# A change to a kernel

A Trainium2 kernel in raw Bass. Each change is traced through the code before it is run; then its result is given, and at the end why.

## The inputs

From the reference program:

~~~python
D_MODEL = 1024
BATCH = 1
SEQ = 1024
DEPTH = 1
D_MIX = D_MODEL
D_SGU = D_MIX // 2
SGU_GROUPS = 4
SGU_GROUP_DIM = D_SGU // SGU_GROUPS
CHUNK = 128
N_HEADS = 8
HEAD_DIM = (D_MIX - D_SGU) // N_HEADS
N_KV_HEADS = 2
GQA_GROUP = N_HEADS // N_KV_HEADS
ROT_DIM = HEAD_DIM // 4
ROPE_THETA = 500000.0
IDX_HEADS = 8
IDX_DIM = 64
TOPK_MAX = 256
Q_BLOCK = 128
D_FF = 4 * D_MODEL
EPS = 1e-6
COL_SIZES = (D_SGU, D_SGU,
             N_HEADS * HEAD_DIM,
             N_KV_HEADS * HEAD_DIM,
             N_KV_HEADS * HEAD_DIM,
             IDX_HEADS * IDX_DIM,
             IDX_DIM,
             IDX_HEADS)
D_IN = sum(COL_SIZES)
_first_inputs = first_inputs
_narrow_inputs = first_inputs
RWKV_WIDTH = D_MODEL // 2
RWKV_HEAD = 64
RWKV_HEADS = RWKV_WIDTH // RWKV_HEAD
DECAY_LORA = 64
AAA_LORA = 64
GATE_LORA = 128
LNX_EPS = 64e-5
DECAY_SCALE = math.exp(-0.5)
SSM_WIDTH = D_MODEL // 2
SSM_GROUP = 16
SSM_GROUPS = SSM_WIDTH // SSM_GROUP
SSM_STATE = 64
def setup_inputs(seed=0):
    out = dict(first_inputs(seed))
    for name, value in second_inputs(seed + 1).items():
        if name != "x":
            out[name + "_2"] = value
    return out
def setup_inputs(seed=0):
    import zlib
    import numpy as np
    out = dict(_drawn_inputs(seed))
    spreads = {}
    factors = {}
    for name, (base, spread) in spreads.items():
        noise = np.random.default_rng([zlib.crc32(name.encode()), seed]).standard_normal(out[name].shape)
        drawn = base * np.exp(spread * noise) if base else spread * noise
        out[name] = __import__('jax').numpy.asarray(drawn.astype(out[name].dtype))
    for name, factor in factors.items():
        out[name] = (out[name] * factor).astype(out[name].dtype)
    return out
~~~

## The kernel

This version passes the check below. Parts that the changes do not touch are left out, as marked.

~~~python
from contextlib import ExitStack
import numpy as np
import concourse.bass as bass
from concourse import mybir
P = 128
S = 1024
D = 1024
HALF = 512
KT = D // P
NT = S // P
D_SGU = 512
HEADS = 8
HD = 64
# ... lines 14 to 59 left out
class Signal:
    def __init__(self, nc, ctx, name):
        self.sem = nc.alloc_semaphore(name) if ctx is None else ctx.enter_context(nc.semaphore(name))
        self.n = 0
    def at(self, count):
        return self.n + count
class Share:
    def __init__(self, of, base, every=1):
        self.sem, self.of, self.base, self.every = of.sem, of, base, every
    def at(self, count):
        return self.of.n + self.base + self.every * count
class Core:
    def __init__(self, nc, ctx, dram):
        self.nc, self.ctx, self.dram = nc, ctx, dram
# ... lines 74 to 81 left out
        self.setup = self.flag("setup_loaded")
        self.slab_loaded = [self.flag(f"slab_loaded_{i}") for i in range(RING)]
        self.slab_used = self.flag("slab_used")
        self.slab_high = self.flag("slab_high")
        self.slab_split = self.flag("slab_split")
        self.tile_high = self.flag("tile_high")
        self.tile_split = self.flag("tile_split")
        self.part_free = self.flag("part_free")
        self.acc_free = self.flag("acc_free")
        self.posted = self.flag("posted")
        self.sq_ready = self.flag("square_ready")
        self.odd_ready = self.flag("odd_square_ready")
        self.pair_summed = self.flag("square_pair_summed")
        self.sq_used = self.flag("square_used")
        self.root_ready = self.flag("root_ready")
        self.scale_ready = self.flag("scale_ready")
        self.scaled = self.flag("scaled")
        self.act_done = self.flag("act_done")
        self.dve_done = self.flag("dve_done")
        self.pool_done = self.flag("pool_done")
        self.pe_done = self.flag("pe_done")
        self.load_done = self.flag("load_done")
        self.store_done = self.flag("store_done")
    def sbuf(self, ctx, name, shape, dt=F32):
        n = self.names[name] = self.names.get(name, 0) + 1
        return ctx.enter_context(self.nc.sbuf_tensor(name if n == 1 else f"{name}_{n}", shape, dt))
# ... lines 108 to 120 left out
    def flag(self, name):
        if self.passing is None:
            return Signal(self.nc, self.ctx, name)
        self.passing.append(Signal(self.nc, None, name))
        return self.passing[-1]
# ... lines 126 to 135 left out
class Chain:
    def __init__(self, eng, of):
        self.eng, self.of, self.n = eng, of, of.n
    def step(self, ins):
        ins.then_inc(self.of.sem, 1)
        self.n += 1
        return self.n
    def wait(self, n=None):
        self.eng.wait_ge(self.of.sem, self.n if n is None else n)
    def __call__(self, ins):
        self.step(ins)
# ... lines 147 to 161 left out
    K.setup.n = 32
def split(dve, chain, x, high, low):
    sem, value = chain
# ... lines 165 to 184 left out
def dense(nc, K, weights, n_tiles, kg, kt, rhs, width, step, on="scalar", post=None, parts=None, to_split=None,
# ... lines 186 to 189 left out
    spans = [(lo, min(HALF, width - lo)) for lo in range(0, width, HALF)]
# ... lines 191 to 196 left out
    ahead, after = K.turn_of_ring()
# ... lines 198 to 207 left out
    with ExitStack() as ctx:
# ... lines 209 to 266 left out
        def drain(eng):
            def tile(i, j):
# ... lines 269 to 274 left out
                step(eng, acc(j), i * un + j, j % 2).then_inc(K.acc_free.sem, 1)
# ... lines 276 to 325 left out
def rms_norm(nc, K, ctx, src, tiles, out, gain, bias=None, add=None, size=None, eps="eps",
             side=None, store=None):
# ... lines 328 to 433 left out
def opening(nc, K, x, of, cos, sin, room, w_val):
    LATER = 2 * KT
    psum = K.psum
    with ExitStack() as ctx:
# ... lines 438 to 447 left out
        _, after = K.turn_of_ring()
        at = {}
        with nc.Block() as block:
# ... lines 451 to 490 left out
            def _(dve):
                c = Chain(dve, K.dve_done)
                def scale(t):
                    dve.wait_ge(K.root_ready.sem, root0 + 2)
                    c.step(dve.tensor_tensor(out=x[:, t, :], in0=x[:, t, :], in1=root, op=ALU.mult))
# ... lines 496 to 503 left out
                for k in range(KT):
# ... lines 505 to 508 left out
                    else:
                        dve.wait_ge(K.slab_used.sem, used0 + RING + k)
                        ins = dve.scalar_tensor_tensor(out=part, in0=w, scalar=silu_c[:, k:k + 1], in1=part,
# ... lines 512 to 516 left out
                c.step(dve.tensor_tensor(out=K.mod[:, 0:KT], in0=psum[:, 6, 0:KT], in1=K.col("b_ada", 0, KT), op=ALU.add))
# ... lines 518 to 522 left out
                for t in (0, 2, 4, 6, 7):
                    c.step(dve.tensor_scalar(x[:, t, :], x[:, t, :], K.mod[:, 8 + t:9 + t], K.mod[:, t:t + 1],
# ... lines 525 to 558 left out
def rotated_product(nc, K, x, parts, rot, cos, sin, room, val, w_idx, w_val):
# ... lines 560 to 564 left out
    ahead, after = K.turn_of_ring()
    assert ahead
    with ExitStack() as ctx:
# ... lines 568 to 576 left out
        swapped, times_sin, times_cos, rotated = (
            K.flag(n).sem for n in ("rot_swapped", "rot_times_sin", "rot_times_cos", "rotated"))
# ... lines 579 to 582 left out
        with nc.Block() as block:
# ... lines 584 to 646 left out
            def _(dve):
# ... lines 648 to 669 left out
                def add_mod(q):
# ... lines 671 to 675 left out
                    else:
                        dve.wait_ge(mod_added.sem, mod_added.n + q)
                        ins = dve.scalar_tensor_tensor(out=to, in0=slots[q % 4], scalar=weight, in1=to, op0=ALU.mult,
# ... lines 679 to 704 left out
def score_at(b):
    return P * (b * (b + 1) // 2)
SCORED = [7, 6, 5, 4, 3, 2]
SIGNED = 2
HALF_ULP = 2.0 ** -24 * (1 + 2.0 ** -20)
def index_scores(nc, K, rot, w_idx, score, bits):
    QI, KI, BANKS, RELUS = 5, 9, 4, 3
    steps = [(b, h) for b in SCORED for h in range(HEADS)]
    with ExitStack() as ctx:
        relu = K.sbuf(ctx, "relu_scores", [P, RELUS, S])
        scores_ready, relu_done, score_added, causal_done = (
            K.flag(n).sem for n in ("scores_ready", "relu_done", "score_added", "causal_done"))
        psum = K.psum
        def keys(bank, n):
            if n <= HALF:
                return psum[:, bank, 0:n]
            return psum[:, bank:bank + 2, :].rearrange("p b f -> p (b f)")[:, 0:n]
        with nc.Block() as block:
            @block.tensor
            def _(pe):
                for i, (b, h) in enumerate(steps):
                    if i >= BANKS:
                        pe.wait_ge(relu_done, i - BANKS + 1)
                    rows, n = slice((h % 2) * HD, (h % 2 + 1) * HD), (b + 1) * P
                    for lo in range(0, n, HALF):
                        w = min(HALF, n - lo)
                        mm = pe.matmul(psum[:, 2 * (i % BANKS) + lo // HALF, 0:w],
                                       rot[rows, QI + h // 2, b * P:(b + 1) * P], rot[rows, KI, lo:lo + w],
                                       start=True, stop=True)
                    mm.then_inc(scores_ready, 1)
            @block.scalar
            def _(act):
                for i, (b, h) in enumerate(steps):
                    act.wait_ge(scores_ready, i + 1)
                    if i >= RELUS:
                        act.wait_ge(score_added, i - RELUS + 1)
                    n = (b + 1) * P
                    act.activation(relu[:, i % RELUS, 0:n], keys(2 * (i % BANKS), n), ACT.Relu, scale=HD ** -0.5) \
                        .then_inc(relu_done, 1)
            @block.vector
            def _(dve):
                for i, (b, h) in enumerate(steps):
                    n = (b + 1) * P
                    s, w = score[:, score_at(b):score_at(b) + n], w_idx[:, b, h:h + 1]
                    dve.wait_ge(relu_done, i + 1)
                    if h == 0:
                        ins = dve.tensor_scalar(s, relu[:, i % RELUS, 0:n], w, None, op0=ALU.mult)
                    else:
                        dve.wait_ge(score_added, i)
                        ins = dve.scalar_tensor_tensor(out=s, in0=relu[:, i % RELUS, 0:n], scalar=w, in1=s,
                                                       op0=ALU.mult, op1=ALU.add)
                    ins.then_inc(score_added, 1)
            @block.gpsimd
            def _(pool):
                for bit in range(31):
                    pool.memset(bits[:, 0, bit:bit + 1], (2 << bit) - 1)
                    pool.memset(bits[:, 1, bit:bit + 1], 1 << bit)
                pool.memset(score[:, 0:score_at(2)], 0.0).then_inc(causal_done, 1)
                pool.wait_ge(causal_done, 1)
                for b in (0, 1):
                    own = score[:, score_at(b) + b * P:score_at(b + 1)]
                    pool.affine_select(out=own, in_=own, pattern=[[-1, P]], compare_op=ALU.is_ge, fill=NEVER,
                                       base=0, channel_multiplier=1).then_inc(causal_done, 1)
                for a, b in enumerate(SCORED):
                    pool.wait_ge(score_added, HEADS * (a + 1))
                    own = score[:, score_at(b) + b * P:score_at(b + 1)]
                    pool.affine_select(out=own, in_=own, pattern=[[-1, P]], compare_op=ALU.is_ge, fill=FAR,
                                       base=0, channel_multiplier=1).then_inc(causal_done, 1)
# ... lines 773 to 778 stand in the diff
    assert ahead
    with ExitStack() as ctx:
        def ints(name, shape):
            return K.sbuf(ctx, name, shape, I32)
        w_high = K.sbuf(ctx, "weight_high", [P, 2, KT * P], F32R)
        w_low = K.sbuf(ctx, "weight_low", [P, 2, KT * P], F32R)
        above = K.sbuf(ctx, "above", [P, 2, S], mybir.dt.uint8)
        signs = K.sbuf(ctx, "signs", [P, SIGNED, S], mybir.dt.bfloat16)
        count = K.sbuf(ctx, "count", [P, TILES])
        below = K.sbuf(ctx, "below_zero", [P, TILES])
        most, side, grow = (K.sbuf(ctx, n, [P, SIGNED]) for n in ("most_less", "side", "to_next"))
        take, sign, test, top = (ints(n, [P, TILES]) for n in ("bit_taken", "sign_bits", "test_bits", "top_bit"))
        step = ints("step_bits", [P, 31, TILES])
# ... lines 792 to 806 stand in the diff
            def _(sp):
                sp.dma_start(w[:], K.dram["w_spatial"]).then_inc(K.load_done.sem, 16)
                sp.dma_start(bias[:], K.dram["b_spatial"].broadcast_to([P, 4, P])).then_inc(K.load_done.sem, 16)
                for s in range(RING, slabs):
                    sp.wait_ge(K.slab_used.sem, used0 + s + 1)
                    sp.dma_start(K.ring[:, s % RING, :], K.dram["w_u"][s - RING]) \
                        .then_inc(K.slab_loaded[s % RING].sem, 16)
                prefetch(sp, K, after, used0, slabs)
            @block.tensor
            def _(pe):
                for s in range(RING):
                    pe.wait_ge(slab_split, s + 1)
                    for kk in range(PER):
                        k, cols = s * PER + kk, slice(kk * D_SGU, (kk + 1) * D_SGU)
                        for n in range(NT):
                            at = slice(n * P, (n + 1) * P)
                            for m, (x, v) in enumerate(((high, w_high), (high, w_low), (low, w_high))):
                                mm = pe.matmul(K.psum[:, n, :], x[:, k, at], v[:, s % 2, cols],
                                               start=(k == 0 and m == 0), stop=(k == KT - 1 and m == 2))
                    mm.then_inc(K.slab_used.sem, 1)
                def sum_mod():
                    pe.wait_ge(token_gelued, NT)
                    for n in range(4):
                        for t in range(KT):
                            mm = pe.matmul(K.psum[:, 7, n * KT + t:n * KT + t + 1], zu[:, n, t * P:(t + 1) * P],
                                           K.const("ones")[:, 0:1], start=True, stop=True)
                    mm.then_inc(K.pe_done.sem, 1)
                for t in range(4):
                    s = RING + t
                    if t == 1:
                        sum_mod()
                    pe.wait_ge(slab_split, s + 1)
                    pe.wait_ge(token_gelued, 2 * t + 2)
                    if t == 3:
                        pe.wait_ge(mod_made.sem, mod_made.n + 1)
                    for k in range(KT):
                        at = slice(k * P, (k + 1) * P)
                        for m, (v, x) in enumerate(((w_high, high), (w_high, low), (w_low, high))):
                            for h in range(2):
                                mm = pe.matmul(K.psum[:, 2 * t + h, :], v[:, s % 2, at],
                                               x[:, k, h * HALF:(h + 1) * HALF],
                                               start=(k == 0 and m == 0), stop=(k == KT - 1 and m == 2))
                    mm.then_inc(K.slab_used.sem, 1)
                pe.wait_ge(mask_made, 1)
                pe.wait_ge(normed, NT)
                for m in range(8):
                    g, h = m // 2, m % 2
                    pe.wait_ge(gate_gelued, m // 2 + 1)
                    for q in range(4):
                        mm = pe.matmul(K.psum[:, m, q * P:(q + 1) * P], zv[:, h * 4 + q, g * P:(g + 1) * P], w[:, g, :],
                                       start=True, stop=True)
                    mm.then_inc(mix_ready, 1)
            @block.scalar
            def _(act):
                def split_high(s):
                    slot = s % RING
                    if s >= 2:
                        act.wait_ge(K.slab_used.sem, used0 + RING + s - 1)
                    act.wait_ge(K.slab_loaded[slot].sem, loaded0[slot] + 16 * (s // RING + 1))
                    act.activation(w_high[:, s % 2, :], K.ring[:, slot, :], ACT.Copy).then_inc(slab_high, 1)
                def gelu_gate(t):
                    act.wait_ge(K.slab_used.sem, used0 + RING + RING + t + 1)
                    act.wait_ge(K.pe_done.sem, pe0 + 1)
                    act.activation(zu[:, t, :], K.psum[:, 2 * t:2 * t + 2, :].rearrange("p b f -> p (b f)"),
                                   ACT.Gelu_apprx_tanh).then_inc(gate_gelued, 1)
                def square(n):
                    act.wait_ge(token_gelued, n + 1)
                    if n:
                        act.wait_ge(squared, n)
                    for g in range(4):
                        ins = act.activation(scrap[:, g * P:(g + 1) * P], zv[:, n, g * P:(g + 1) * P], ACT.Square,
                                             accum_out=ms[:, n, g:g + 1])
                    ins.then_inc(squared, 1)
                def gelu(n):
                    act.activation(zv[:, n, :], K.psum[:, n, :], ACT.Gelu_apprx_tanh).then_inc(token_gelued, 1)
                def scale(n):
                    for g in range(4):
                        z = zv[:, n, g * P:(g + 1) * P]
                        ins = act.activation(z, z, ACT.Copy, scale=ms[:, n, g:g + 1])
                    ins.then_inc(normed, 1)
                def count_signs(i):
                    act.wait_ge(test_made, i + 1)
                    for j in range(SIGNED):
                        b = SCORED[j]
                        if i:
                            act.wait_ge(signs_counted, SIGNED * (i - 1) + j + 1)
                        act.activation(signs[:, j, 0:(b + 1) * P], score[:, score_at(b):score_at(b + 1)], ACT.Sign,
                                       scale=side[:, j:j + 1], bias=test[:, j:j + 1].bitcast(F32),
                                       accum_out=count[:, j:j + 1]).then_inc(signs_counted, 1)
                split_high(0)
                split_high(1)
                for i in range(31):
                    count_signs(i)
                    if i == 1:
                        split_high(2)
                    if i == 4:
                        split_high(3)
                    if i == 6:
                        split_high(4)
                    if i == 8:
                        act.wait_ge(K.slab_used.sem, used0 + RING + RING)
                        for n in range(4):
                            gelu(n)
                    if i == 9:
                        for n in range(4, NT):
                            gelu(n)
                    if i == 10:
                        split_high(5)
                    if 10 <= i < 18:
                        square(i - 10)
                    if i in (14, 17):
                        gelu_gate((i - 14) // 3)
                    if i in (15, 18):
                        split_high(6 + (i - 15) // 3)
                    if i == 18:
                        act.wait_ge(squared, NT)
                        act.activation(ms[:], ms[:], ACT.Sqrt, scale=1.0 / P, bias=K.col("eps")).then_inc(root_made, 1)
                    if 20 <= i < 24:
                        if i == 20:
                            act.wait_ge(inverted, 1)
                        scale(2 * (i - 20))
                        scale(2 * (i - 20) + 1)
                    if i in (24, 25):
# ... lines 930 to 935 stand in the diff
                for m in range(8):
                    g, h = m // 2, m % 2
                    pool.wait_ge(mix_biased, m + 1)
                    pool.tensor_tensor(out=zu[:, g, h * HALF:(h + 1) * HALF], in0=mixed[:, m % 4, :],
                                       in1=zu[:, g, h * HALF:(h + 1) * HALF], op=ALU.mult).then_inc(K.pool_done.sem, 1)
            @block.vector
            def _(dve):
                c = Chain(dve, K.dve_done)
                def split_low(s):
                    dve.wait_ge(slab_high, high0 + s + 1)
                    dve.tensor_tensor(out=w_low[:, s % 2, :], in0=K.ring[:, s % RING, :],
                                      in1=w_high[:, s % 2, :].bitcast(F32), op=ALU.subtract).then_inc(slab_split, 1)
                def add_bias(m):
                    g = m // 2
                    dve.wait_ge(mix_ready, m + 1)
                    if m >= 4:
                        dve.wait_ge(K.pool_done.sem, pool0 + m - 3)
                    dve.scalar_tensor_tensor(
                        out=mixed[:, m % 4, :].rearrange("p (n t) -> p n t", n=4),
                        in0=K.psum[:, m, :].rearrange("p (n t) -> p n t", n=4), scalar=K.col("g_sgu_v", g),
                        in1=bias[:, g:g + 1, :].broadcast_to([P, 4, P]), op0=ALU.mult, op1=ALU.add) \
                        .then_inc(mix_biased, 1)
                counted = [0, 0]
                def keys(j):
                    b = SCORED[j]
                    return score[:, score_at(b):score_at(b + 1)]
                def count_above(j, limit, op=ALU.is_ge):
                    if counted[j % 2]:
                        c.wait(counted[j % 2])
                    counted[j % 2] = c.step(dve.tensor_scalar(
# ... lines 966 to 976 stand in the diff
                                                           in1=found[:, cols], op0=ALU.logical_shift_left,
                                                           op1=ALU.bitwise_or))
                def next_test(cols, bit, added):
                    c.wait(added)
                    return c.step(dve.tensor_tensor(out=test[:, cols], in0=found[:, cols], in1=step[:, bit, cols],
                                                    op=ALU.bitwise_or))
                def add_mod_bias():
                    dve.wait_ge(K.pe_done.sem, pe0 + 1)
                    c(dve.tensor_tensor(out=K.mod[:, 16:48], in0=K.psum[:, 7, 0:32], in1=K.col("b_ada", 16, 32),
                                        op=ALU.add))
                    dve.scalar_tensor_tensor(out=K.mod[:, 32:40], in0=K.mod[:, 32:40], scalar=1.0,
                                             in1=K.col("g_pre_ffn", 0, 8), op0=ALU.add, op1=ALU.mult)
                    for first, gain in ((16, "g_post_mix"), (40, "g_post_ffn")):
                        ins = dve.tensor_tensor(out=K.mod[:, first:first + 8], in0=K.mod[:, first:first + 8],
                                                in1=K.col(gain, 0, 8), op=ALU.mult)
                    ins.then_inc(mod_made.sem, 1)
                split_low(0)
                split_low(1)
                for j in range(TILES):
                    count_above(j, 0.0)
                c.wait()
                c(dve.tensor_scalar(below[:], count[:], TOPK - 0.5, None, op0=ALU.is_lt))
                c(dve.tensor_copy(take[:], below[:]))
                c(dve.tensor_scalar(sign[:], take[:], 31, 31, op0=ALU.logical_shift_left, op1=ALU.arith_shift_right))
                c.step(dve.tensor_scalar(side[:], below[:, theirs], 2.0, -1.0, op0=ALU.mult, op1=ALU.add))
                for j in range(SIGNED):
                    limit = (SCORED[j] + 1) * P - 2 * TOPK + 1.0
                    c.step(dve.tensor_scalar(most[:, j:j + 1], below[:, j:j + 1], -2.0 * limit - 0.5, limit, op0=ALU.mult,
                                             op1=ALU.add))
                c(dve.tensor_scalar(top[:], sign[:], -(1 << 31), None, op0=ALU.bitwise_and))
                c.step(dve.tensor_copy(found[:, ours], top[:, ours]))
                c.step(dve.memset(found[:, theirs], 0))
                wide = [P, 31, TILES]
                c(dve.tensor_tensor(out=step[:], in0=bits[:, 0, :].unsqueeze(2).broadcast_to(wide),
# ... lines 1011 to 1022 stand in the diff
                        add_mod_bias()
                    if i == 20:
                        dve.wait_ge(root_made, 1)
                        dve.reciprocal(ms[:], ms[:]).then_inc(inverted, 1)
# ... lines 1027 to 1033 stand in the diff
                    theirs_taken = c.step(dve.tensor_tensor(out=take[:, theirs], in0=count[:, theirs], in1=most[:],
                                                            op=ALU.is_le))
                    added = add_bit(ours, bit, taken)
                    theirs_added = add_bit(theirs, bit, theirs_taken)
                    if bit:
                        tested = next_test(ours, bit - 1, added)
                        next_test(theirs, bit - 1, theirs_added)
                        c.wait()
                        dve.sem_inc(test_made, 1)
                c.wait()
                add_bias(6)
                add_bias(7)
                c(dve.tensor_tensor(out=found[:, theirs], in0=found[:, theirs], in1=top[:, theirs], op=ALU.bitwise_or))
                for j in range(SIGNED):
                    count_above(j, found[:, j:j + 1].bitcast(F32), ALU.is_gt)
                c(dve.scalar_tensor_tensor(out=grow[:], in0=found[:, theirs].bitcast(F32), scalar=-HALF_ULP, in1=side[:],
                                           op0=ALU.mult, op1=ALU.mult))
                c(dve.scalar_tensor_tensor(out=grow[:], in0=count[:, theirs], scalar=TOPK - 0.5, in1=grow[:],
                                           op0=ALU.is_ge, op1=ALU.mult))
                c(dve.tensor_tensor(out=found[:, theirs].bitcast(F32), in0=found[:, theirs].bitcast(F32), in1=grow[:],
                                    op=ALU.add))
                K.dve_done.n = c.n
    K.slab_high.n += slabs
    K.load_done.n += 32
    K.pool_done.n += 8
    K.pe_done.n += 1
    mod_made.n += 1
    K.slab_used.n += slabs
    for f in K.slab_loaded:
        f.n += 32
def attend(nc, K, rot, val, never, found, out, gated):
    Q, KK = 0, 4
    LOGITS, TURNED, VALUES = 0, 4, 6
    COPIES, SUMS = 4, 4
    order = SCORED + [1, 0]
    steps = [(b, u) for b in order for u in range(HEADS)]
    pairs = len(steps) // 2
    banks = [(i, half) for i, (b, _) in enumerate(steps) for half in range(1 if b < 4 else 2)]
    bank_of = {step: n for n, step in enumerate(banks)}
    last_bank = [max(n for n, (of, _) in enumerate(banks) if of == i) for i in range(len(steps))]
    with ExitStack() as ctx:
        logit = rot[:, 5:5 + COPIES, :]
        above = K.sbuf(ctx, "above", [P, S], mybir.dt.uint8)
        equal, rank = K.sbuf(ctx, "equal", [P, S]), K.sbuf(ctx, "rank", [P, S])
        count, need = K.sbuf(ctx, "count", [P, 1]), K.sbuf(ctx, "ties_needed", [P, 1])
        turned = K.sbuf(ctx, "p_turned_sbuf", [P, 2, NT, 2, 4, P])
        low = K.sbuf(ctx, "minus_max", [P, 2, HEADS])
        total = K.sbuf(ctx, "exp_sum", [P, SUMS, HEADS])
        y_t = K.sbuf(ctx, "y_by_feature", [P, 2, HALF])
        y = K.sbuf(ctx, "y_by_token", [P, 2, HEADS, HD])
        scrap = K.sbuf(ctx, "square_out", [P, HEADS * HD])
        ms = K.sbuf(ctx, "mean_square", [P, 2])
        power = K.sbuf(ctx, "power", [P, 1])
        (logits_ready, logits_masked, exp_done, p_turned, p_copied_even, p_copied_odd, pv_ready, y_evicted, y_by_token,
         sum_inverted, y_made, y_squared, mean_made, inverted, y_scaled, y_turned, y_stored, power_set) = (K.flag(n).sem for n in (
             "logits_ready", "logits_masked", "exp_done", "p_turned", "p_copied_even", "p_copied_odd", "pv_ready",
             "y_evicted", "y_by_token", "sum_inverted", "y_made", "y_squared", "y_mean_made", "y_inverted", "y_scaled",
             "y_turned", "y_stored", "power_set"))
        psum = K.psum
        p_copied = (p_copied_even, p_copied_odd)
        gated_squares = turned[:, 1].rearrange("p k g j t -> p (k g j t)").rearrange("p (t s) -> p t s", s=S)
        gated_root = rot[:, 9, :]
        gated_squared, gated_summed, gated_rooted, gated_normed = K.sq_ready, K.sq_used, K.root_ready, K.scaled
        def keys(bank, n):
            if n <= HALF:
                return psum[:, bank, 0:n]
            return psum[:, bank:bank + 2, :].rearrange("p b f -> p (b f)")[:, 0:n]
        def wait_copied(eng, n):
            eng.wait_ge(p_copied[n % 2], n // 2 + 1)
        def turned_bank(n):
            i, half = banks[n]
            b, u = steps[i]
            k, width = 4 * half, min(4, b + 1 - 4 * half)
            return (turned[:, (i // HEADS) % 2, k:k + width, u % 2, u // 2, :],
                    psum[:, TURNED + n % 2, 0:width * P].rearrange("p (k t) -> p k t", t=P))
# ... lines 1109 to 1117 left out
        with nc.Block() as block:
# ... lines 1119 to 1207 left out
            def _(act):
                def exponentials(i):
# ... lines 1210 to 1214 left out
                    act.activation(logit[:, i % COPIES, 0:n], logit[:, i % COPIES, 0:n], ACT.Exp, scale=-1.0,
                                   bias=low[:, a % 2, u:u + 1], accum_out=total[:, a % SUMS, u:u + 1]) \
# ... lines 1217 to 1220 left out
                def mean_square(a):
# ... lines 1222 to 1224 left out
                    act.activation(scrap[:], y[:, a % 2].rearrange("p h d -> p (h d)"), ACT.Square,
                                   accum_out=ms[:, a % 2:a % 2 + 1]).then_inc(y_squared, 1)
# ... lines 1227 to 1229 left out
                act.activation(gated_root, psum[:, VALUES:VALUES + 2, :].rearrange("p b f -> p (b f)"), ACT.Ln,
                               scale=1.0 / D_SGU, bias=K.col("eps")).then_inc(gated_rooted.sem, 1)
# ... lines 1232 to 1245 left out
            def _(dve):
                c = Chain(dve, K.dve_done)
                selected = []
                def select(j, part):
                    s, n = never[:, score_at(SCORED[j]):score_at(SCORED[j] + 1)], (SCORED[j] + 1) * P
                    found_j, same, at = found[:, j:j + 1].bitcast(F32), equal[:, 0:n], rank[:, 0:n]
                    if part == 0:
                        c(dve.tensor_scalar(above[:, 0:n], s, found_j, None, op0=ALU.is_gt, op1=ALU.add,
                                            accum_out=count[:]))
                    if part == 1:
                        c(dve.tensor_scalar(same, s, found_j, None, op0=ALU.is_equal))
                    if part == 2:
                        c(dve.tensor_scalar(need[:], count[:], -1.0, float(TOPK), op0=ALU.mult, op1=ALU.add))
# ... lines 1259 to 1268 left out
                def mask(i):
                    b, u = steps[i]
                    a, n = i // HEADS, (b + 1) * P
                    if u == 0 and a < len(SCORED):
# ... lines 1273 to 1276 left out
                    dve.tensor_tensor_reduce(out=logit[:, i % COPIES, 0:n], in0=keys(LOGITS + 2 * (i % 2), n),
                                             in1=never[:, score_at(b):score_at(b + 1)], scale=-HD ** -0.5,
                                             scalar=3.0e38, op0=ALU.add, op1=ALU.min,
                                             accum_out=low[:, a % 2, u:u + 1]).then_inc(logits_masked, 1)
# ... lines 1281 to 1312 left out
                for i in range(len(steps) + 18):
                    if i < len(steps):
                        mask(i)
                    if i // HEADS + 1 < len(SCORED):
# ... lines 1317 to 1334 left out
def mix_and_ffn(nc, K, x_twin, room_twin, hid_twin, weights, x_from, w_up, w_down, gain, bias, first, x_dram, kept, out=None):
# ... lines 1336 to 1338 left out
    ahead, after = K.turn_of_ring()
# ... lines 1340 to 1380 left out
    with ExitStack() as ctx:
# ... lines 1382 to 1450 left out
        def wait(eng, of, count):
            eng.wait_ge(of.sem, of.at(count))
# ... lines 1453 to 1471 left out
        def wait_taken(eng, j):
            who, count = takers[j]
            wait(eng, {"PE": sq_summed, "DVE": acc_added, "POOL": pool_added}[who], count)
# ... lines 1475 to 1490 left out
        with nc.Block() as block:
# ... lines 1492 to 1650 left out
            def _(pe):
# ... lines 1652 to 1676 left out
                def sum_acc(bank, of, count):
                    wait(pe, acc_added, count)
# ... lines 1679 to 1799 left out
            def _(act):
# ... lines 1801 to 1839 left out
                def square_x(group, h, t, count, first_tile=0):
                    act.wait_ge(added.sem, added0 + count)
# ... lines 1842 to 1873 left out
                def round_term(of, count):
                    if count:
                        wait(act, t_made, count)
# ... lines 1877 to 1913 left out
                def square_hidden(at, count, signal):
                    wait(act, relu_done, count)
# ... lines 1916 to 2016 left out
                for i in range(PAIRS):
                    if i:
                        count = relu_21(i - 1)
                        if i + 1 < PAIRS:
                            wait(act, relu_done, count)
                            seed(i + 1)
                        square_hidden(tiles(records[(i - 1) % 2], 6), count, h21_made)
# ... lines 2024 to 2130 left out
            def _(dve):
# ... lines 2132 to 2142 left out
                def wait_root(count):
                    wait(dve, root_made, count)
# ... lines 2145 to 2148 left out
                def step(ins):
                    made[0] += 1
                    ins.then_inc(tmp_made.sem, 1)
                def add_scaled(h, t, of, column, count, tmp, root_o, op=ALU.add):
                    wait_read()
                    step(dve.scalar_tensor_tensor(out=tmp, in0=of, scalar=K.mod[:, column + t:column + t + 1],
# ... lines 2155 to 2158 left out
                    last_read[:] = [added, added0 - added.n + count + 1]
# ... lines 2160 to 2201 left out
                def rest_of_first_h(k):
# ... lines 2203 to 2205 left out
                    if bias is None:
                        ins = dve.tensor_tensor(out=low, in0=of, in1=high, op=ALU.subtract)
                    else:
                        ins = dve.scalar_tensor_tensor(out=low, in0=of, scalar=bias(k), in1=high, op0=ALU.add, op1=ALU.subtract)
# ... lines 2210 to 2214 left out
                def make_term(of, a, b, sign=None):
                    if sign is None:
                        ins = dve.tensor_tensor(out=wide(of[2]), in0=a, in1=b, op=ALU.subtract)
                    else:
                        ins = dve.scalar_tensor_tensor(out=wide(of[2]), in0=a, scalar=-1.0, in1=b, op0=ALU.mult, op1=ALU.subtract)
                    ins.then_inc(t_made.sem, 1)
                def rest_of_term(of, count):
                    wait(dve, t_rounded, count)
# ... lines 2223 to 2287 left out
                def add_early(h, t, of, count, op=ALU.add):
                    wait(dve, y_kept, count)
# ... lines 2290 to 2298 left out
                def add_second(h, t, count):
                    add_scaled(h, t, output_of(h, t), 40, count, tmp_down, root_o_down, ALU.add if t < OUTS else ALU.subtract)
# ... lines 2301 to 2525 left out
def shift_and_features(nc, K, normed, h, parts, parts_dram, decay_dram, gate_dram, mag, s5_dram):
# ... lines 2527 to 2536 left out
    ahead, after = K.turn_of_ring()
# ... lines 2538 to 2556 left out
    with ExitStack() as ctx:
# ... lines 2558 to 2625 left out
        with nc.Block() as block:
            @block.vector
            def _(dve):
                c = Chain(dve, K.dve_done)
                def done(event, ins):
                    assert c.step(ins) == dve_at[event]
# ... lines 2632 to 2657 left out
                    done(("before", j, g), dve.tensor_tensor(out=tmp[:, g, :], in0=run[:, g, :], in1=rate[:, g, :],
                                                             op=ALU.subtract))
# ... lines 2660 to 2767 left out
                def inputs_to_state(o):
# ... lines 2769 to 2773 left out
                    c.step(dve.tensor_tensor(out=win[:, o], in0=spread(x, B), in1=powers(0, B), op=ALU.mult))
# ... lines 2775 to 2777 left out
                def state_to_outputs(o):
# ... lines 2779 to 2781 left out
                    c.step(dve.tensor_tensor(out=q[:, o], in0=spread(x, PW), in1=powers(0, PW), op=ALU.mult))
# ... lines 2783 to 2966 left out
            def _(pe):
# ... lines 2968 to 2983 left out
                def gate_lora(j, g):
# ... lines 2985 to 2987 left out
                    c.step(pe.matmul(psum[:, bank, :], up[:, 1, j * P:(j + 1) * P], zm[:, 4, at(g)], start=True, stop=True))
                def rates(j, g):
# ... lines 2990 to 2993 left out
                    c.step(pe.matmul(psum[:, 5, :], up[64:128, 0, cols], zm[64:128, 0, at(g)], start=True, stop=True))
                def sums(j, g):
# ... lines 2996 to 2998 left out
                    c.step(pe.matmul(psum[:, 6 + g, :], K.const("head_ones"), norm[:, g, :], start=True, stop=True))
                def bonus_sums(j, g):
                    pe.wait_ge(dve_sem, dve_at["rk", j, g])
                    c.step(pe.matmul(psum[:, 6 + g, :], K.const("head_ones"), e0[:, g, :], start=True, stop=True))
# ... lines 3003 to 3047 left out
            def _(act):
                c = Chain(act, K.act_done)
                def done(event, ins):
                    assert c.step(ins) == act_at[event]
# ... lines 3052 to 3086 left out
                    act.wait_ge(dve_sem, dve_at["before", j, g])
# ... lines 3088 to 3167 left out
def rwkv_chunks(nc, K, parts_dram, con, decay, y, bonus, gate, room, more_room, u_tokens, u_dram):
    H, LEVELS = HEADS, 4
    with ExitStack() as ctx:
        def buf(name, shape):
            return K.sbuf(ctx, name, list(shape))
        def signals(*names):
            return [K.flag(n).sem for n in names]
# ... lines 3175 to 3230 left out
        with nc.Block() as block:
# ... lines 3232 to 3568 left out
            def _(dve):
# ... lines 3570 to 3579 left out
                def mask_low(n):
                    dve.wait_ge(low_ready, n + 1)
                    for odd in range(2):
                        ins = dve.tensor_tensor(
# ... lines 3584 to 3619 left out
                def make_rho(n):
                    dve.wait_ge(rho_ready, n + 1)
                    for c in range(2):
                        ins = dve.tensor_tensor(out=rho[:, c], in0=bank_heads(4 + c)[:, 0:WT, :],
                                                in1=parts[:, n % 2, RHO, :, c * CH:(c + 1) * CH], op=ALU.add)
                    ins.then_inc(rho_made, 1)
                def make_y(n):
                    dve.wait_ge(inside_copied, 2 * n + 2)
                    dve.wait_ge(y_ready, n + 1)
                    for c in range(2):
                        at = y[:, :, n * P + c * CH:n * P + (c + 1) * CH]
                        ins = dve.tensor_tensor(out=at, in0=bank_heads(5)[:, c * WT:(c + 1) * WT, :], in1=at, op=ALU.add)
# ... lines 3632 to 3636 left out
                def norm(n):
# ... lines 3638 to 3642 left out
                    for j in range(WT):
                        ins = dve.scalar_tensor_tensor(out=at[:, j, :], in0=at[:, j, :], scalar=K.col("lnx_w", j),
# ... lines 3645 to 3693 left out
            def _(pool):
# ... lines 3695 to 3709 left out
                def decays(n):
                    if n:
                        pool.wait_ge(m_made, n)
                    for c in range(2):
                        ins = pool.tensor_tensor(
# ... lines 3715 to 3740 left out
    ahead, after = K.turn_of_ring()
# ... lines 3742 to 3815 left out
    ahead, after = K.turn_of_ring()
# ... lines 3817 to 3902 left out
def ssm_blocks(nc, K, s5, u, y):
# ... lines 3904 to 3906 left out
    with ExitStack() as ctx:
# ... lines 3908 to 3913 left out
        (u_turned, u_copied, v_ready, out_ready, out_copied, y_turned, y_made) = (K.flag(n).sem for n in (
# ... lines 3915 to 3919 left out
        with nc.Block() as block:
            @block.vector
            def _(dve):
                c = Chain(dve, K.dve_done)
                for b in range(2):
                    ready = c.step(dve.memset(x[:, b, :, :, 0:1], 0.0))
                for four in range(QUADS):
# ... lines 3927 to 3930 left out
                    for m, (v, e) in enumerate(((v_re, er), (v_im, ei), (v_im, er), (v_re, ei))):
                        if four:
                            c.wait(at["states", four - 1])
                        c.step(dve.tensor_tensor(out=t[:, m], in0=v, in1=e, op=ALU.mult))
                    at["turned", four] = c.n
                    c.wait(c.n - 2)
                    c.step(dve.tensor_tensor(out=t[:, 0], in0=t[:, 0], in1=t[:, 1], op=ALU.add))
                    c.wait(c.n - 1)
                    c.step(dve.tensor_tensor(out=t[:, 2], in0=t[:, 2], in1=t[:, 3], op=ALU.subtract))
                    for o in range(2):
                        c.wait(at["turned", four] + 1 + o)
                        for i in range(4):
                            s = 4 * four + i
                            c.step(dve.tensor_tensor_scan(run[:, o, i, :], mag[:, s:s + 1].broadcast_to([P, P]),
# ... lines 3945 to 3950 left out
                    for m, (r, e) in enumerate(((r_re, e_re), (r_im, e_im), (r_re, e_im), (r_im, e_re))):
                        c.step(dve.tensor_tensor(out=t[:, m, :, 1:P], in0=r, in1=e, op=ALU.mult))
                    for o, op in ((0, ALU.subtract), (1, ALU.add)):
                        c.wait(c.n - 2 + o)
                        c.step(dve.tensor_tensor(out=x[:, four % 2, o, :, 1:P], in0=t[:, 2 * o, :, 1:P],
# ... lines 3956 to 4048 left out
def combine(nc, K, ya, yb, ys, gate, gate_dram):
    dram = K.dram
    with ExitStack() as ctx:
        stage = K.sbuf(ctx, "sigmoid", [P, 2, 2, HALF])
        gated, mixed = K.flag("glu_gated"), K.flag("glu_mixed")
# ... lines 4054 to 4056 left out
        def mix(dve, t, j):
# ... lines 4058 to 4062 left out
            dve.tensor_tensor(out=tile, in0=tile, in1=stage[:, j], op=ALU.mult).then_inc(mixed.sem, 1)
            dve.wait_ge(mixed.sem, t + 1)
# ... lines 4065 to 4071 left out
def build(nc, dram):
    with ExitStack() as ctx:
        K = Core(nc, ctx, dram)
        full, narrow = KT * P, WT * P
        K.ring_order = [
            (dram["w_ada"], full), (dram["w_rot"], full), (dram["w_v"], full),
            (dram["w_out"], full), ([dram["w_shift"][t] for t in SHIFT_ORDER], full), (dram["w_u2"], full),
            (dram["w_rwkv_proj"], narrow), (dram["w_glu"][0:KT], narrow), (dram["w_glu"][KT:2 * KT], narrow),
            (dram["w_out2"], full),
        ]
        load_setup(nc, K)
        K.passing = []
        x_t = dram["x"].rearrange("(t p) s -> p t s", p=P)
        merged, merged_operand = K.twin(ctx, "merged", [P, KT, S])
        with ExitStack() as proj:
# ... lines 4087 to 4089 left out
            score = K.sbuf(proj, "score", [P, score_at(NT)])
            bits = K.sbuf(proj, "bit_table", [P, 2, 31], I32)
            found = K.sbuf(proj, "found_bits", [P, len(SCORED)], I32)
            zu = merged[:, 0:4, :]
            zv = merged[:, 4:8, :].rearrange("p t (a f) -> p (t a) f", f=D_SGU)
            with ExitStack() as inner:
                parts = K.pair(inner, "h", [P, KT, S])
                with ExitStack() as angles:
# ... lines 4098 to 4101 left out
                    rotated_product(nc, K, merged, parts, rot, cos, sin, score, val, w_idx, w_val)
                index_scores(nc, K, rot, w_idx, score, bits)
                select_and_gate(nc, K, parts, zu, zv, score, bits, rot, found)
            attend(nc, K, rot, val, score, found, merged[:, 4:8, :], merged[:, 0:4, :])
# ... lines 4106 to 4186 left out
def lay_out(x):
    w_in, q0 = x["w_in"][0], 2 * D_SGU
# ... lines 4189 to 4210 left out
    out = {
        "cols": cols, "consts": shape_constants(), "x": np.ascontiguousarray(x["x"][0].T),
        "positions": x["positions"], "w_ada": x["w_ada"][0].reshape(KT, P, 6, D).transpose(2, 0, 1, 3).reshape(6 * KT, P, D), "w_u": slabs(w_in[:, 0:512], KT),
        "w_rot": slabs(w_rot, KT), "w_v": k_slabs(w_in[:, 512:1024], D_SGU),
# ... lines 4215 to 4271 left out
~~~

## The check

Each version is built for the chip and then run in the instruction-level simulator with its race detector on. The run must end, and the outputs must be finite and agree with the reference within bounds. A version can fail by a data race, a semaphore race, a deadlock, NaN or inf, wrong values, a read of memory that it has not written, or a refusal by the build. The simulator fills memory that was never written with NaN and refuses most reads of bytes that still belong to an earlier tile.

## Change 1, to the kernel above

~~~diff
--- before.py
+++ after.py
@@ -773,6 +773,8 @@
 def select_and_gate(nc, K, parts, zu, zv, score, bits, rot, found):
     high, low = parts
     PER, TILES = 2, len(SCORED)
+    NARROW, FOLDS = TILES - 1, 4
+    LEFT = (SCORED[NARROW] + 1) * P >> (FOLDS - 1)
     ours, theirs = slice(SIGNED, TILES), slice(0, SIGNED)
     slabs = 2 * RING
     ahead, after = K.turn_of_ring()
@@ -792,15 +794,16 @@
         w = K.sbuf(ctx, "w_spatial", [P, 4, P])
         bias = K.sbuf(ctx, "b_spatial", [P, 4, P])
         ms = K.sbuf(ctx, "mean_squares", [P, NT, 4])
-        scrap = K.sbuf(ctx, "square_out", [P, D_SGU])
+        marks = K.sbuf(ctx, "marks", [P, (SCORED[NARROW] + 1) * P])[:]
         mixed = rot[:, 7:9, :].rearrange("p o (b f) -> p (o b) f", b=2)
+        scrap = mixed[:, 0, :]
         used0, loaded0, load0 = K.slab_used.n, [f.n for f in K.slab_loaded], K.load_done.n
         pool0, pe0 = K.pool_done.n, K.pe_done.n
         mod_made = K.shared_flag("mod_added")
         (slab_split, token_gelued, gate_gelued, squared, root_made, inverted, normed, mask_made, mix_ready,
-         mix_biased, test_made, signs_counted) = (K.flag(n).sem for n in (
+         mix_biased, test_made, signs_counted, narrow_folded) = (K.flag(n).sem for n in (
              "gate_slab_split", "token_gelued", "gate_gelued", "gate_squared", "gate_root",
-             "gate_inverted", "gate_normed", "gate_mask_made", "mix_ready", "mix_biased", "test_made", "signs_counted"))
+             "gate_inverted", "gate_normed", "gate_mask_made", "mix_ready", "mix_biased", "test_made", "signs_counted", "narrow_folded"))
         slab_high, high0 = K.slab_high.sem, K.slab_high.n
         with nc.Block() as block:
             @block.sync
@@ -930,6 +933,18 @@
                         gelu_gate(i - 22)
             @block.gpsimd
             def _(pool):
+                def fold_narrow(i):
+                    b = SCORED[NARROW]
+                    pool.wait_ge(test_made, i + 1)
+                    pool.tensor_scalar(marks, score[:, score_at(b):score_at(b + 1)], test[:, NARROW:NARROW + 1].bitcast(F32),
+                                       None, op0=ALU.is_ge).then_inc(narrow_folded, 1)
+                    for n in range(1, FOLDS):
+                        width = (b + 1) * P >> n
+                        pool.wait_ge(narrow_folded, FOLDS * i + n)
+                        pool.tensor_tensor(out=marks[:, 0:width], in0=marks[:, 0:width], in1=marks[:, width:2 * width],
+                                           op=ALU.add).then_inc(narrow_folded, 1)
+                for i in range(31):
+                    fold_narrow(i)
                 pool.wait_ge(K.load_done.sem, load0 + 32)
                 pool.tensor_tensor(out=w[:], in0=w[:], in1=K.const("t_ge_s").unsqueeze(1).broadcast_to([P, 4, P]),
                                    op=ALU.mult).then_inc(mask_made, 1)
@@ -966,11 +981,17 @@
                         above[:, j % 2, 0:(SCORED[j] + 1) * P], keys(j), limit, None, op0=op, op1=ALU.add,
                         accum_out=count[:, j:j + 1]))
                     return counted[j % 2]
-                def count_tests(done):
+                def count_tests(i, done):
                     c.wait(done)
-                    for j in range(SIGNED, TILES):
-                        done = count_above(j, test[:, j:j + 1].bitcast(F32))
-                    return done
+                    for j in range(SIGNED, NARROW):
+                        count_above(j, test[:, j:j + 1].bitcast(F32))
+                def count_folded(i):
+                    dve.wait_ge(narrow_folded, FOLDS * (i + 1))
+                    c.wait(counted[NARROW % 2])
+                    counted[NARROW % 2] = c.step(dve.tensor_scalar(
+                        above[:, NARROW % 2, 0:LEFT], marks[:, 0:LEFT], 1.0, None, op0=ALU.mult, op1=ALU.add,
+                        accum_out=count[:, NARROW:NARROW + 1]))
+                    return counted[NARROW % 2]
                 def add_bit(cols, bit, taken):
                     c.wait(taken)
                     return c.step(dve.scalar_tensor_tensor(out=found[:, cols], in0=take[:, cols], scalar=bit,
@@ -1011,12 +1032,12 @@
                                     in1=sign[:].unsqueeze(1).broadcast_to(wide), op=ALU.bitwise_and))
                 c(dve.tensor_tensor(out=step[:], in0=step[:], in1=bits[:, 1, :].unsqueeze(2).broadcast_to(wide),
                                     op=ALU.bitwise_xor))
-                c.wait(next_test(theirs, 30, c.n))
+                tested = next_test(ours, 30, c.n)
+                c.wait(next_test(theirs, 30, tested))
                 dve.sem_inc(test_made, 1)
-                tested = next_test(ours, 30, c.n)
                 for i in range(31):
                     bit = 30 - i
-                    all_counted = count_tests(tested)
+                    count_tests(i, tested)
                     if i in (2, 5, 7, 11, 16, 19):
                         split_low(2 + (2, 5, 7, 11, 16, 19).index(i))
                     if i == 18:
@@ -1027,7 +1048,7 @@
                     if i in (28, 29, 30):
                         add_bias(2 * (i - 28))
                         add_bias(2 * (i - 28) + 1)
-                    c.wait(all_counted)
+                    c.wait(count_folded(i))
                     taken = c.step(dve.scalar_tensor_tensor(out=take[:, ours], in0=count[:, ours], scalar=TOPK - 0.5,
                                                             in1=below[:, ours], op0=ALU.is_ge, op1=ALU.not_equal))
                     dve.wait_ge(signs_counted, SIGNED * (i + 1))
~~~

### Trace

1. The hunks, in order.
 - Constants: `TILES` = 6, so `NARROW` = 5 and `FOLDS` = 4. `SCORED[5]` = 2, so `LEFT` = 384 >> 3 = 48.
 - Buffers: `marks` [128, 384] is new. `scrap` moves from its own 512 columns to `mixed[:, 0, :]`, that is, into `rot[:, 7]`.
 - Semaphores: `narrow_folded` is added.
 - Pool: `fold_narrow(i)` runs for 31 trips, placed ahead of the wait on `load_done` and the mask multiply that raises `mask_made`.
 - Vector: `count_tests` now counts j = 2, 3, 4. `count_folded` counts tile 5 from `marks[:, 0:48]`.
 - Vector setup: `next_test(ours, 30)` moves ahead of the first `sem_inc(test_made, 1)`.
 - Vector loop: `c.wait(all_counted)` becomes `c.wait(count_folded(i))`.

2. Fold arithmetic. The comparison fills `marks[:, 0:384]` from `score[:, score_at(2):score_at(3)]`, which is 768 - 384 = 384 columns. The folds use widths 192, 96 and 48, with in1 at 192:384, 96:192 and 48:96. Every read column was written in the same trip. The last 48 columns hold integers up to 8, so the uint8 `above` output holds them, and the accumulator sums at most 384. The count is exact.

3. Values of `narrow_folded`. In trip 0 the comparison raises it to 1. The folds wait for 1, 2, 3 and raise it to 2, 3, 4. The vector side waits for 4. In trip 15 the comparison gives 61, the folds end at 64, and the wait is for 64. In trip 30 the range is 121 to 124, with a wait for 124. Only pool increments it, and each of its instructions waits for the previous one, so no other increment can meet these waits.

4. Could trip i + 1 overwrite `marks` while the vector engine still reads it? The comparison waits `test_made` ≥ i + 2. That increment follows `c.wait()`, which comes after `c.wait(count_folded(i))`. The read is therefore complete, and the buffer is safe.

5. Does pool read `test[:, 5:6]` after it is written? At setup, `tested = next_test(ours, 30, c.n)` is followed by `c.wait(next_test(theirs, 30, tested))`, and only then `sem_inc`. In the loop, `next_test(ours, ...)` precedes `c.wait()` and `dve.sem_inc(test_made, 1)`. The next overwrite comes after the wait for 4(i + 1), which follows pool's read. The moved line is needed and is correct.

6. `above` and `count`. `count_tests` uses slots 0, 1, 0. `count_folded` uses slot 1 and waits `counted[1]`, left by j = 3. The next trip's j = 3 waits the value that `count_folded` stored. `taken` reads `count[:, 2:6]` after a wait on the last of those chain steps, whose value requires all the earlier increments. This closes.

7. Operand legality. The pool operands `marks`, `score` and `test` are all SBUF, so the rule that GpSimd cannot touch PSUM is kept. A [P, 1] fp32 pointer is used for the comparison. The Trainium skill does not list which comparison ops pool takes in a tensor_scalar, so a little doubt stays there. Space falls: 1536 B replaces 2048 B per partition.

8. Does `scrap` collide with `mixed`? The squares write columns of `mixed[:, 0, :]` at i = 10 to 17. `add_bias(0)` writes the same bytes after `mix_ready` ≥ 1. That needs `pe.wait_ge(normed, NT)`, which comes from `scale`, reached only after `act.wait_ge(squared, NT)` at i = 18. Each square after the first waits `squared` ≥ n. The accesses are ordered.

9. Pool's order now matters. `mask_made` has one producer:
 `pool.tensor_tensor(out=w[:], ...).then_inc(mask_made, 1)`, which stands after `for i in range(31): fold_narrow(i)`. Pool's waits are taken in program order, so it must pass `pool.wait_ge(test_made, i + 1)` for i = 30, a wait for 31, before it makes the mask. Who needs the mask? The PE does: `pe.wait_ge(mask_made, 1)` stands in front of all eight mixing groups, the only increments of `mix_ready`. And the vector engine needs `mix_ready`: `dve.wait_ge(mix_ready, m + 1)` in `add_bias(m)`. The question is whether any `add_bias` runs before `test_made` can reach 31.

10. `test_made` by hand. Setup gives 1. The end of trip i gives i + 2 while `bit` is non-zero. The end of trip 0 gives 2, of trip 15 gives 17, of trip 27 gives 29. The end of trip 28 would give 30, and of trip 29 would give 31.
 The vector loop holds `if i in (28, 29, 30): add_bias(2 * (i - 28))`, placed before `c.wait(count_folded(i))`.
 On entering trip 28, `test_made` is 29. Pool can run `fold_narrow(28)`, which waits for 29, and then stops at `fold_narrow(29)`, which waits for 30. The vector engine runs `count_tests(28, ...)` and then `add_bias(0)`, where it waits `mix_ready` ≥ 1. The PE is held at `mask_made` ≥ 1. Pool can reach that instruction only after 31 arrives on `test_made`, and the vector engine cannot issue even the 30th increment from inside `add_bias(0)`.

11. Could anything else break the cycle? ACT does not increment `test_made`, `mask_made` or `mix_ready`. Its own `count_signs(29)` waits for `test_made` ≥ 30 and stops too. The two vector sites of `sem_inc(test_made, 1)` are setup and the end of the loop body. Nothing printed offers another mask producer. The cycle is closed: vector waits on PE, PE on pool, pool on vector. It does not depend on timing. In the code before the change the mask multiply was pool's first instruction and waited only for the two loads, so trip 28 could go through.

12. Do other waits hang earlier? At i = 18 `add_mod_bias` waits `pe_done`, which comes from `sum_mod` after eight gelus, and those need no pool work. At i = 20 `root_made` comes from ACT at i = 18. The split at i = 19 needs slab 7, raised by `split_high(7)` on ACT at i = 18. None passes through pool, so trips 0 to 27 proceed.

13. Weighing. The new sharing of `marks`, `test`, `above` and `scrap` is ordered, and the fold sum is right. The remaining build doubt is pool's comparison op, which is small. The circular wait in trip 28 is met on every schedule, before any output can be compared. The forecast is a deadlock: vector in `add_bias(0)`, PE at `mask_made`, pool at `test_made` ≥ 30.

Verdict before the run: it deadlocks (chance of passing: 2 in 100).

### Result

The version deadlocked.

~~~text
DeadlockException: Deadlock detected!
simulate(): machine quiescent with 19 timeline(s) still parked — deadlock:
  core 0 I-2310: parked on SemWait { wait: SyncWait { sync_type: semaphore, id: 148, ant_name: Some("gate_mask_made"), wait_mode: sem_ge_imm, wait_value: Some(1), wait_reg: None }, receive_overhead_ns: 12 }
  core 0 I-2621: parked on SemWait { wait: SyncWait { sync_type: semaphore, id: 151, ant_name: Some("test_made"), wait_mode: sem_ge_imm, wait_value: Some(30), wait_reg: None }, receive_overhead_ns: 4 }
  core 0 I-2865: parked on SemWait { wait: SyncWait { sync_type: semaphore, id: 151, ant_name: Some("test_made"), wait_mode: sem_ge_imm, wait_value: Some(30), wait_reg: None }, receive_overhead_ns: 35 }
[cut]
~~~

## Trying a fix

Steps 9 to 11 found this fault. The message parks one timeline on `gate_mask_made` at 1 and two on `test_made` at 30, then is cut. The mask multiply must precede `fold_narrow(29)`; standing first on pool, it needs only the loads.

~~~diff
--- before.py
+++ after.py
@@ -944,9 +944,9 @@
                         pool.tensor_tensor(out=marks[:, 0:width], in0=marks[:, 0:width], in1=marks[:, width:2 * width],
                                            op=ALU.add).then_inc(narrow_folded, 1)
-                for i in range(31):
-                    fold_narrow(i)
                 pool.wait_ge(K.load_done.sem, load0 + 32)
                 pool.tensor_tensor(out=w[:], in0=w[:], in1=K.const("t_ge_s").unsqueeze(1).broadcast_to([P, 4, P]),
                                    op=ALU.mult).then_inc(mask_made, 1)
+                for i in range(31):
+                    fold_narrow(i)
                 for m in range(8):
                     g, h = m // 2, m % 2
~~~

The mask no longer depends on `test_made`, so `add_bias(0)` can pass in trip 28. In trip 30 `add_bias(4)` waits for pool's first multiply, which now stands behind `fold_narrow(30)`. That fold needs `test_made` at 31, raised at the end of trip 29, so no second cycle forms. No buffer or count changes. A race or a value error that the deadlock hid is the remaining risk, and the traced order speaks against it. Chance of passing: 92 in 100.

The patched version passed the check.

The pass confirms that the cycle is gone and that no race or wrong value stood behind it in the simulator; the patched version was not run on a chip. The patch cures the fault and keeps every fold. It gives up folds that start before the two loads land; any place before `fold_narrow(29)` would do. "Now stands behind" is false: the first mixing multiply already followed `fold_narrow(30)` in the failing version.

## Why change 1 failed

The deciding rule comes from the code's waits: each engine takes its own in program order, so a producer placed behind a wait cannot help to meet that wait. Before the change the mask multiply stood ahead of all other pool work and needed the two loads alone. The Trainium skill's page on debugging hangs names unsatisfiable semaphore waits as a cause, so a chip would hang too (not run).

The trace in hindsight. The forecast was right, by the real cause. Steps 9 and 10 decided it, and they hold. Step 12 is wrong where it says that the gelus need no pool work and that none of its waits passes through pool. ACT reaches those gelus, the square root and `split_high(7)` only behind `count_signs(i)`, which waits on `test_made`, and from trip 0 on the vector engine raises `test_made` only after `count_folded(i)` has waited for pool's folds. Its conclusion stands, because `fold_narrow(0)` to `fold_narrow(28)` need `test_made` at 29 at most, which the end of trip 27 gives. The patched version keeps the same folds, `scrap` sharing and pool comparison, so its pass settles step 7's doubt about the `is_ge` op on pool for the build and simulator only. Nothing decisive rested on a left-out line.

To carry over. When a loop that waits on another engine's progress is placed ahead of an existing producer on the same queue, find every consumer of that producer and check whether the awaited engine needs one of them before it can give the loop's last increments.
